# A change to a kernel

A Trainium2 kernel in raw Bass. Each change is traced through the code before it is run; then its result is given, and at the end why.

## The inputs

From the reference program:

~~~python
D_MODEL = 1024
BATCH = 1
SEQ = 256
DEPTH = 2
CTX_LEN = 256
GRID_W = 64
N_EVEN = (DEPTH + 1) // 2
N_ODD = DEPTH // 2
EPS = 1e-6
MLA_HEADS = 8
QK_NOPE = 64
QK_ROPE = 32
QK_HEAD = QK_NOPE + QK_ROPE
V_HEAD = 64
Q_LORA = 384
KV_LORA = 256
ROPE_BASE = 10000.0
Q_BLOCK = 128
FNET_GROUPS = 4
FNET_GROUP_W = 128
FNET_W = FNET_GROUPS * FNET_GROUP_W
CONF_GROUPS = 4
CONF_W = 512
CONF_WIDTH = 31
SC_W = 512
SC_WIDTH = 3
D_FF = -(-8 * D_MODEL // (3 * 256)) * 256
EVEN_KV_END = Q_LORA + KV_LORA + QK_ROPE
EVEN_IN = EVEN_KV_END + FNET_W
EVEN_MIX = MLA_HEADS * V_HEAD + FNET_W
ODD_IN = 2 * CONF_W + 3 * SC_W
ODD_MIX = CONF_W + SC_W
DEPTH_2 = 1
N_MIXERS = 2
N_MOD = 6
NORM_EPS = 1e-6
NA_HEADS = 16
NA_HEAD_DIM = D_MODEL // NA_HEADS
NA_WIN_H = 8
NA_WIN_W = 16
HY_FILTER_WIDTH = 64
HY_EMB_DIM = 33
HY_BANDS = (HY_EMB_DIM - 1) // 2
HY_SHORT_WIDTH = 3
HY_DECAY_TARGET = 1e-2
HY_SHORT_DECAY_PCT = 0.3
HY_LONG_DECAY_PCT = 1.5
D_FF_2 = 2816
FFN_CONV_WIDTH = 3
def setup_inputs(seed=0):
    out = dict(first_inputs(seed))
    for name, value in second_inputs(seed + 1).items():
        if name != "x":
            out[name + "_2"] = value
    return out
def setup_inputs(seed=0):
    import zlib
    import numpy as np
    out = dict(_drawn_inputs(seed))
    spreads = {}
    factors = {'ctx': 4.611,
     'a_q_ln_g': 8.0,
     'a_kv_ln_g': 8.0,
     'a_w_uq': 2.678,
     'a_w_uk': 2.957,
     'a_q_norm_g': 8.0,
     'a_k_norm_g': 8.0,
     'b_conf_dw_b': 8.0,
     'b_conf_ln_g': 7.388,
     'b_conf_ln_b': 8.0,
     'l0_norm1_2': 8.0,
     'l0_na_q_gain_2': 8.0,
     'l0_na_k_gain_2': 8.0,
     'l0_na_rpb_2': 8.0,
     'l0_ffn_conv_b_2': 31.669,
     'l0_norm2_2': 8.0}
    for name, (base, spread) in spreads.items():
        noise = np.random.default_rng([zlib.crc32(name.encode()), seed]).standard_normal(out[name].shape)
        drawn = base * np.exp(spread * noise) if base else spread * noise
        out[name] = jnp.asarray(drawn.astype(out[name].dtype))
    for name, factor in factors.items():
        out[name] = (out[name] * factor).astype(out[name].dtype)
    return out
~~~

## The kernel

This version passes the check below. Parts that the changes do not touch are left out, as marked.

~~~python
import math
from contextlib import ExitStack
import numpy as np
import concourse.bass as bass
from concourse import mybir
P = 128
D = 1024
KT = D // P
T = 256
F_FF = 2816
FT = F_FF // P
EPS = 1e-6
LAYERS = 3
MODS = 6 * KT
MLA_H, NOPE, ROPE_D, QK, VH = 8, 64, 32, 96, 64
QL_T, KVL_T, FN_T = 3, 2, 4
CONF_K, SC_K, CG = 31, 3, 4
NA_H, NA_D, GRID_W, WIN = 16, 64, 64, 16
ROWS = T // GRID_W
# ... lines 20 to 25 stand in the diff
LEAD = 4
PROBS = 3
# ... lines 28 to 35 stand in the diff
W_FF0 = W_OUT0 + KT
W_IN1, N_IN1 = W_FF0 + 3 * FT, 20
W_OUT1 = W_IN1 + N_IN1
# ... lines 39 to 53 left out
RAW_STREAM = [g for g in STREAM if g != STREAM[3]]
# ... lines 55 to 58 left out
def sums_before(g):
    return sum(n < g for n in SUM_GROUPS)
# ... lines 61 to 67 left out
def ada_issue_table():
    at = {RING + 2: 18, RING + 3: 20}
    at.update({14: 21, 17: 23, 18: 25, 19: 28, 20: 30, 21: 37, 22: 38, 23: 39, 24: 40, 25: 44})
    for w0, sums, first, cap in ((W_FF0, FF0_SUMS, 40, 92), (W_FF1, FF1_SUMS, 88, 116)):
# ... lines 72 to 87 left out
def columns(sizes):
    out, at = {}, 0
    for name, n in sizes:
        out[name] = (at, at + n)
        at += n
    return out, at
PARAMS, N_PARAMS = columns([
    ("c", LAYERS * KT * 2), ("ada_b", LAYERS * MODS), ("norm1", LAYERS * KT), ("norm2", LAYERS * KT),
    ("q_ln", QL_T), ("kv_ln", KVL_T), ("q_norm", 1), ("k_norm", 1), ("k_nope", 1),
    ("conf_dw", CG * CONF_K), ("conf_b", CG), ("ln_g", CG), ("ln_b", CG), ("sc_dw", CG * SC_K),
# ... lines 98 to 104 stand in the diff
    + [(("qk", i), 8) for i in range(UNITS)])
SQ_ORDER = (0, 1, 5, 2, 3, 4, 6, 7)
STAT_ORDER = ([("norm", 0), ("norm", 1), "kv", ("mq", 0), ("mq", 1), ("mk", 0), ("mk", 1), ("mk", 2), ("mk", 3), ("norm", 5), ("norm", 2), ("norm", 3), ("conf", 0),
               ("conf", 1),
               ("norm", 4), ("norm", 6)] + [("qk", i) for i in range(UNITS)] + [("norm", 7)])
def constant_table():
    t = np.zeros((P, N_CONSTS), np.float32)
    def put(name, a):
        c0, _ = CONSTS[name]
        t[:a.shape[0], c0:c0 + a.shape[1]] = a
    put("ident", np.eye(P))
    put("ones", np.ones((P, 1)))
    row = np.arange(P)[:, None]
# ... lines 118 to 122 left out
    inv = np.float32(10000.0) ** (-np.arange(per_axis, dtype=np.float32) / np.float32(per_axis))
    n = np.arange(T)
    row, col = (n // GRID_W).astype(np.float32), (n % GRID_W).astype(np.float32)
    ang = np.concatenate([row[:, None] * inv, col[:, None] * inv], axis=1).astype(np.float32)
    cos, sin = np.zeros((P, T), np.float32), np.zeros((P, T), np.float32)
    cos[NOPE:QK] = np.concatenate([np.cos(ang), np.cos(ang)], axis=1).T
    sin[QK:] = np.concatenate([-np.sin(ang), np.sin(ang)], axis=1).T
    put("rope", cos + sin)
    by_tile = lambda a: a.reshape(2, P, ROPE_D).transpose(1, 0, 2).reshape(P, 2 * ROPE_D)
    put("q_cos", by_tile(np.concatenate([np.cos(ang), np.cos(ang)], axis=1)))
    put("q_sin", by_tile(np.concatenate([-np.sin(ang), np.sin(ang)], axis=1)))
    c = np.arange(P)
    w = 2 * np.pi * np.outer(c, c) / P
    put("dft_c", np.concatenate([np.cos(w), np.sin(w)], axis=1))
    w = 2 * np.pi * (np.outer(n, n) % T) / T
# ... lines 138 to 147 stand in the diff
    ALU, ACT, AX = mybir.AluOpType, mybir.ActivationFunctionType, mybir.AxisListType
    MUL, ADD, SUB = ALU.mult, ALU.add, ALU.subtract
    ctx = ExitStack()
    with ctx:
        def sb(name, shape, dt=fp):
            return ctx.enter_context(nc.sbuf_tensor(name, shape, dt))
        def sem(name):
            return ctx.enter_context(nc.semaphore(name))
# ... lines 156 to 158 left out
        a_raw = sb("a_raw", [P, AGRP, BLK])
        xT = sb("xT", [P, KT, T])
        h_hi = sb("h_hi", [P, KT, 2 * T + 2], fr)
        h_lo = sb("h_lo", [P, KT, 2 * T + 2], fr)
# ... lines 163 to 166 left out
        gain = sb("gain", [P, KT])
# ... lines 168 to 173 left out
        o_unit = ada_s[:].rearrange("p (b t) -> p b t", b=2)
# ... lines 175 to 177 left out
        tmp = big[:, 4096:6144].rearrange("p (k t) -> p k t", k=KT)
        keysT = big[:, 0:4096].rearrange("p (h t) -> p h t", h=8)
        querT = big[:, 4096:6144].rearrange("p (h t) -> p h t", h=8)
        vals = sb("vals", [P, 4, D])
        work = sb("work", [P, (PROBS + 4) * 512])
        prob = work[:, 0:PROBS * 512].rearrange("p (b t) -> p b t", b=PROBS)
        probT = work[:, PROBS * 512:].rearrange("p (b e k t) -> p b e k t", b=2, e=2, k=4)
        nmax = sb("nmax", [P, 32])
# ... lines 186 to 192 left out
        bank = [ctx.enter_context(nc.psum_tensor(f"bank{i}", [P, 2 * T], fp)) for i in range(8)]
# ... lines 194 to 196 left out
        def cc(name, lo=0, hi=None):
            c0, c1 = CONSTS[name]
            return con[:, c0 + lo:(c1 if hi is None else c0 + hi)]
        ident, ones = cc("ident"), cc("ones")
# ... lines 201 to 210 left out
        q_cos, q_sin = (cc(name).rearrange("p (t d) -> p t d", t=2) for name in ("q_cos", "q_sin"))
# ... lines 212 to 219 left out
        confp = vals[:, 0:2, :].rearrange("p a b -> p (a b)")[:, 0:CG * 288].rearrange("p (g t) -> p g t", g=CG)
        cacc = vals[:, 2, :].rearrange("p (g t) -> p g t", g=CG)
        ccen = vals[:, 3, :].rearrange("p (g t) -> p g t", g=CG)
        tap = work[:, 1536:1536 + TAP_RING * T].rearrange("p (b t) -> p b t", b=TAP_RING)
        csq = work[:, 512:1536].rearrange("p (g t) -> p g t", g=CG)
        h_whole = ([vals[:, 0:2, :].rearrange("p a b -> p (a b)")[:, 1152 + k * T:1152 + (k + 1) * T] for k in range(3)]
                   + [big[:, 3104:3104 + T]] + [tmp[:, k, :] for k in range(4, KT)])
        scp = big[:, 2048:2048 + CG * 264].rearrange("p (g t) -> p g t", g=CG)
        sacc = big[:, 4096:4096 + CG * T].rearrange("p (g t) -> p g t", g=CG)
        bias = sb("bias", [P, BIASES, GRID_W, DRS])
# ... lines 230 to 240 stand in the diff
        taps = sb("taps", [P, 2, 4])
        SCALED = T + 2
        s_hi = [h_hi[:, k, T:T + SCALED] for k in range(KT)]
        s_lo = [h_lo[:, k, T:T + SCALED] for k in range(KT)]
# ... lines 245 to 248 left out
        first_gate, first_up = (vals[:, 1, e * 512:(e + 1) * 512].rearrange("p (b t) -> p b t", b=2) for e in range(2))
        first_inv_row = vals[:, 2, 0:T]
# ... lines 251 to 254 left out
        a_loaded = [sem(f"a_loaded{i}") for i in range(AGRP)]
        fourth_loaded = [sem(f"fourth_group_loaded{i}") for i in range(AGRP)]
        hi_done, split_done, w_used = sem("w_hi_done"), sem("w_split_done"), sem("w_used")
        a_used = sem("ada_block_used")
        full = [sem(f"bank{i}_full") for i in range(8)]
# ... lines 260 to 267 left out
        ada_summed, sum_mods = sem("ada_block_summed"), sem("summed_mods_ready")
        ctx_summed = sem("ada_block_summed_for_context")
        krsq_ready, kr_taken, rope_ready = sem("rope_sq"), sem("rope_taken"), sem("rope_ready")
        tmp_ready, hhi_ready, hlo_ready = sem("norm_scaled"), sem("h_hi_ready"), sem("h_lo_ready")
# ... lines 272 to 275 left out
        f1_ready, o_hi, o_lo = sem("dft1_ready"), sem("mix_hi"), sem("mix_lo")
# ... lines 277 to 285 left out
        nmax_ready, exp_ready, rinv_ready, pT_ready, pv_done, o_copied, o_normed = (
            sem("nmax_ready"), sem("exp_ready"), sem("row_sums_inverted"), sem("probT_ready"), sem("pv_done"),
            sem("heads_copied"), sem("heads_normed"))
        sg_ready, conf_ready, cen_ready, csq_ready = (
            sem("sigmoid_ready"), sem("gated"), sem("centred"), sem("centred_sq"))
# ... lines 291 to 297 stand in the diff
        pT_other = sem("probT_ready_by_vector")
        dve_seq, act_seq = sem("dve_step"), sem("act_step")
# ... lines 300 to 305 left out
        tiles, last_taken, made_count = {}, [None] * 8, [0] * 8
# ... lines 307 to 315 left out
            place_tile(("sum", name), b, (root_ready, STAT_ORDER.index(name) + 1))
# ... lines 317 to 319 left out
                place_tile(("inv", n), 2, (inv_copied, 1))
# ... lines 321 to 323 left out
                place_tile(("inv", n), n // 2 + 1, (first_inv, n // 2))
                return
            place_stat(("norm", n), 7)
            place_tile(("inv", n), {1: 4, 6: 6}.get(n, 5), (tmp_ready, KT * (n + 1)))
# ... lines 328 to 330 left out
            place_tile(("columns", g), (3, 4)[n % 2] if n < 4 else 6, (mod_ready, n + 1), (ada_turned, n + 1))
# ... lines 332 to 342 left out
        place_tile(("sum", "ql"), 5, (q_biased, 1))
# ... lines 344 to 349 left out
        place_tile("rope", 2, (k_row_copied, 1))
# ... lines 351 to 371 left out
                place_tile((name, "sc", n), (7, 0, 1, 6)[n % 4], (exp_ready, at0 + n + 1))
# ... lines 373 to 391 left out
                place_tile(("inv", 5), 6, (tmp_ready, KT * 6))
# ... lines 393 to 406 left out
        for half in range(2):
            place_tile(("csum", half), 4, (cen_ready, half + 1))
            place_stat(("conf", half), 5)
            place_tile(("inv", "conf", half), 5, (cn_ready, half + 1))
# ... lines 411 to 435 left out
        def write_tile(pe, name):
            b, _, before = tiles[name]
# ... lines 438 to 452 left out
        NORMS = [("x", T, 0, 0, 0), ("c", 0, 1, 0, 0), ("x", 0, 0, 0, 1), ("x", T, 0, 1, 0),
                 ("x", 0, 0, 1, 1), ("c", T, 1, 2, 0), ("x", 0, 0, 2, 0), ("x", T, 0, 2, 1)]
        UPDATES = [0, 0, 1, 2, 3, 4, 4, 5]
# ... lines 456 to 465 left out
        def _(sp):
# ... lines 467 to 473 left out
            def ada_to(n):
                while ada_next[0] < n:
                    m = ada_next[0]
                    s, g = m % AGRP, STREAM[m // AGRP]
                    if g not in RAW_STREAM:
                        sp.dma_start(vals[:, s, :], ada[AGRP * g + s]).then_inc(fourth_loaded[s], 16)
                    else:
                        at = RAW_STREAM.index(g)
                        old = RAW_STREAM[at - 1] if at else -1
                        if old in ROW_GROUPS:
                            sp.wait_ge(a_used, AGRP * row_place(old) + s + 1)
                        elif old >= 0:
                            sp.wait_ge(ada_summed, AGRP * sums_before(old) + s + 1)
                        if g == 34:
                            sp.wait_ge(bias_used, NA_H)
                        sp.dma_start(a_raw[:, s, :], ada[AGRP * g + s]).then_inc(a_loaded[s], 16)
# ... lines 490 to 510 left out
            for pair in range(KT // 2):
                tiles_of = slice(2 * pair, 2 * pair + 2)
# ... lines 513 to 515 left out
        @block.gpsimd
        def _(pool):
            nc.gpsimd.memset(eps[:], EPS).then_inc(const_ready, 1)
# ... lines 519 to 529 stand in the diff
                    pool.wait_ge(*squared(n, k))
                    nc.gpsimd.tensor_tensor(v[:, 0, :], v[:, 0, :], v[:, k, :], ADD).then_inc(added, 1)
                    pooled[0] += 1
# ... lines 533 to 541 stand in the diff
            pool.wait_ge(lsq_ready, QL_T)
            for k in range(1, QL_T):
                if k > 1:
                    pool.wait_ge(latents_added, k - 1)
                nc.gpsimd.tensor_tensor(q_sq[:, 0:T], q_sq[:, 0:T], q_sq[:, k * T:(k + 1) * T], ADD).then_inc(latents_added, 1)
            pool.wait_ge(lsq_ready, QL_T + KVL_T)
            kv_squares = sq.rearrange("p k t -> p (k t)")
            nc.gpsimd.tensor_tensor(kv_squares[:, 0:2 * T], kv_squares[:, 0:2 * T], kv_squares[:, 2 * T:4 * T], ADD)\
# ... lines 550 to 553 left out
            for m, (g, k) in enumerate(POOL_TAPS):
# ... lines 555 to 559 left out
                first = tap[:, (m - 1) % TAP_RING, :] if k == 1 else cacc[:, g, :]
                nc.gpsimd.tensor_tensor(cacc[:, g, :], first, tap[:, m % TAP_RING, :], ADD).then_inc(pool_taps, 1)
                if k == POOL_K - 1:
                    pool.wait_ge(pool_taps, added_to(m))
                    pool.wait_ge(base_ready, POOL_CONV.index(g) + 1)
                    nc.gpsimd.tensor_tensor(cacc[:, g, :], cacc[:, g, :], ccen[:, g, :], ADD).then_inc(pool_taps, 1)
            add_squares(4)
# ... lines 567 to 589 stand in the diff
            hi_next = [0]
            steps = [0]
            def split_hi(w, s, turn):
# ... lines 593 to 595 left out
                nc.scalar.copy(w_hi[:, s, :], w_raw[:, s, :]).then_inc(hi_done, 1)
# ... lines 597 to 607 left out
            def root(name, width, bias=eps):
                b = wait_tile(act, ("sum", name))
# ... lines 610 to 613 left out
            def ada_copy(g):
# ... lines 615 to 617 left out
                nc.scalar.copy(ada_s[:], b[:, :]).then_inc(ada_copied, 1)
            def cond_copy(n, halves=range(2)):
                for half in halves:
                    b = wait_tile(act, ("cond", n, half))
                    nc.scalar.copy(cond_row[n][:, half * 512:(half + 1) * 512], b[:, :]).then_inc(cond_copied, 1)
            def square(n, k):
                src, upd = NORMS[n][0], UPDATES[n]
# ... lines 625 to 636 left out
            def shift(n, k):
                _, c0, col, layer, which = NORMS[n]
                act.wait_ge(tmp_ready, KT * n + k + 1)
                sh = mods[:, layer, 3 * KT * which + k, col:col + 1]
                nc.scalar.activation(h_hi[:, k, c0:c0 + T], tmp[:, k, :], ACT.Identity, bias=sh).then_inc(hhi_ready, 1)
# ... lines 642 to 644 left out
            def scaled_hi(layer, k):
                act.wait_ge(x_updated, 2 * layer * KT + k + 1)
                if k == 0:
                    act.wait_ge(gain_ready, layer + 1)
                    m0 = 3 * KT
                    nc.scalar.copy(h_hi[:, :, 2 * T:2 * T + 2],
                                   mods[:, layer, m0:m0 + KT, 0:1].broadcast_to([P, KT, 2])).then_inc(s_hi_ready, 1)
                nc.scalar.activation(s_hi[k][:, 0:T], xT[:, k, :], ACT.Copy, scale=gain[:, k:k + 1]).then_inc(s_hi_ready, 1)
# ... lines 653 to 672 left out
            def exponential(name, at0, query_scale, n):
                b = wait_tile(act, (name, "sc", n))
# ... lines 675 to 681 stand in the diff
                    if name == "na" and n % 4 == 3:
                        return
                    b = wait_tile(act, (name, "tr", n))
                    j, e = n // 2, n % 2
                    if j >= 2:
                        act.wait_ge(pv_done, at0 + 2 * (j - 1))
                    nc.scalar.copy(probT[:, j % 2, e, :, :], b[:, :].rearrange("p (k q) -> p k q", k=4))\
                        .then_inc(pT_ready, 1)
                def out_copied(p):
                    b = wait_tile(act, (name, "o", p))
                    if p >= 2:
                        act.wait_ge(o_lo, o0 + p - 1)
# ... lines 694 to 700 stand in the diff
                            exponential(name, at0, query_scale, n)
                        if n >= 2:
                            turned(n - 2)
                    if 1 <= j <= LEAD:
                        split_to(w_next + j - 1)
                    if j >= 4 and j % 2 == 0:
                        out_hi(j // 2 - 2)
                    if j >= 3 and j % 2:
                        out_copied(j // 2 - 1)
                for n in (2 * heads - 2, 2 * heads - 1):
                    turned(n)
                out_hi(heads // 2 - 2)
                out_copied(heads // 2 - 1)
                out_hi(heads // 2 - 1)
            def ffn(layer):
                w0, g0 = (W_FF0, W_FF1, W_FF2)[layer], FT * layer
                split_to(w0 + LEAD - 1)
                def turn(i, splits_on=True, more=True):
# ... lines 719 to 723 left out
                    def activate(s):
                        b = tiles[("up", layer, s)][0]
                        if layer < 2:
                            act.wait_ge(w_used, 6 * i + (w0 + 2 * s + 2))
                            nc.scalar.activation(act_f[:, s, :], bank[b][:, 0:T], ACT.Silu).then_inc(ff_act, 1)
                        else:
                            act.wait_ge(pads_ready, 1)
                            act.wait_ge(up_normed, 4 * i + (2 * s + 1))
                            nc.scalar.activation(gpad[:, s, 1:T + 1], gate_scaled[:, s, :], ACT.Identity,
                                                 bias=shift_cols[:, s:s + 1]).then_inc(ff_pad, 1)
# ... lines 734 to 737 left out
                    def high(s):
                        act.wait_ge(ff_mul, 2 * i + (g0 + s + 3))
                        nc.scalar.copy(g_hi[:, s, :], gate_f[:, s, :]).then_inc(ff_hi, 1)
# ... lines 741 to 760 left out
                    b = wait_tile(act, ("inv", 7))
# ... lines 762 to 774 left out
                    b = wait_tile(act, ("inv", n))
# ... lines 776 to 944 left out
            def tap_products(n):
                for m in range(made[0], made[0] + n):
                    g, k = POOL_TAPS[m]
                    src, wk = confp[:, g, 1 + k:1 + k + T], pc("conf_dw", CONF_K * g + k)
# ... lines 949 to 958 left out
            for j in range(N_IN1):
# ... lines 960 to 972 left out
                elif 8 <= j < 16 and j % 2 == 0:
# ... lines 974 to 976 left out
                    nc.scalar.copy(sgate[:, g % 2, :], b[:, 0:T]).then_inc(scc_ready, 1)
# ... lines 978 to 981 left out
                if j >= 16:
                    g = j - 16
                    act.wait_ge(sc_out, g + 1)
                    nc.scalar.copy(h_hi[:, 4 + g, 0:T], sacc[:, g, :]).then_inc(o_hi, 1)
# ... lines 986 to 990 left out
            for half in range(2):
# ... lines 992 to 995 left out
                for g in (2 * half, 2 * half + 1):
                    act.wait_ge(conf_out, g + 1)
                    nc.scalar.copy(h_hi[:, g, 0:T], cacc[:, g, :]).then_inc(o_hi, 1)
# ... lines 999 to 1010 left out
            def row_root(i):
                c0, c1 = STATS["qk", i]
                act.wait_ge(rows_summed, i + 1)
                nc.scalar.activation(stat[:, c0:c1], stat[:, c0:c1], ACT.Sqrt, bias=(eps if i < 8 else eps_h)[:],
                                     scale=1.0 / NA_D if i < 8 else 1.0).then_inc(root_ready, 1)
# ... lines 1016 to 1021 stand in the diff
            def value_copy(half, t):
                b = wait_tile(act, ("v2", half, t))
                nc.scalar.copy(vals[:, t, half * 512:(half + 1) * 512], b[:, :]).then_inc(v_ready, 1)
# ... lines 1025 to 1045 left out
        def _(dve):
            lo_next = [0]
            seq = [0]
            def step(ins):
                seq[0] += 1
                ins.then_inc(dve_seq, 1)
                dve.wait_ge(dve_seq, seq[0])
# ... lines 1053 to 1062 left out
            def ada_take(g):
                dve.wait_ge(ada_turned, row_place(g) + 1)
                at = PARAMS["ada_b"][0]
                mflat = mods[:].rearrange("p l m c -> p (l m) c")
                dst, b = mflat[:, AGRP * g:AGRP * (g + 1), :], par[:, at + AGRP * g:at + AGRP * (g + 1)]
                bank_of = bank[tiles["columns", g][0]]
# ... lines 1069 to 1110 left out
            def norm_gain(n):
                src, c0, col, layer, which = NORMS[n]
                m0 = 3 * KT * which
# ... lines 1114 to 1129 left out
            def scaled_lo(layer, k):
                if k == 0:
                    dve.wait_ge(s_hi_ready, (KT + 1) * layer + 1)
                    m0 = 3 * KT
                    nc.vector.tensor_tensor(h_lo[:, :, 2 * T:2 * T + 2],
                                            mods[:, layer, m0:m0 + KT, 0:1].broadcast_to([P, KT, 2]),
                                            h_hi[:, :, 2 * T:2 * T + 2].bitcast(fp), SUB).then_inc(s_lo_ready, 1)
                dve.wait_ge(s_hi_ready, (KT + 1) * layer + k + 2)
                nc.vector.scalar_tensor_tensor(out=s_lo[k][:, 0:T], in0=xT[:, k, :], scalar=gain[:, k:k + 1],
                                               in1=s_hi[k][:, 0:T].bitcast(fp), op0=MUL, op1=SUB).then_inc(s_lo_ready, 1)
            def scale(n, k):
                v = ctxT if NORMS[n][0] == "c" else xT
                if n in (2, 4):
                    dve.wait_ge(first_inv, n // 2)
# ... lines 1144 to 1151 stand in the diff
                dve.wait_ge(hhi_ready, KT * n + k + 1)
                nc.vector.scalar_tensor_tensor(
                    out=h_lo[:, k, c0:c0 + T], in0=tmp[:, k, :], scalar=mods[:, layer, m0 + k, col:col + 1],
                    in1=h_hi[:, k, c0:c0 + T].bitcast(fp), op0=ADD, op1=SUB).then_inc(hlo_ready, 1)
# ... lines 1156 to 1165 left out
            def first_gain(k0):
                step(nc.vector.scalar_tensor_tensor(
                    out=gain[:, k0:k0 + 4], in0=mods[:, 0, KT + k0:KT + k0 + 4, 0], scalar=1.0,
                    in1=pc("norm1", k0, 4), op0=ADD, op1=MUL))
            def biased_maxima(n0):
                added_at = {}
# ... lines 1172 to 1193 stand in the diff
                c = STATS["mq", 0][0] + row_of(n)
                nc.vector.tensor_tensor(nmax[:, n:n + 1], nmax[:, n:n + 1], stat[:, c:c + 1], MUL)\
                    .then_inc(nmax_ready, 1)
            def attention(name, heads, at0, o0, w_next):
                def turned(n):
                    b = wait_tile(dve, (name, "tr", n))
                    j, e = n // 2, n % 2
                    if j >= 2:
                        dve.wait_ge(pv_done, at0 + 2 * (j - 1))
                    nc.vector.tensor_copy(probT[:, j % 2, e, :, :], b[:, :].rearrange("p (k q) -> p k q", k=4))\
                        .then_inc(pT_other, 1)
                def row_sums(p):
                    dve.wait_ge(exp_ready, at0 + 4 * (p + 1))
                    nc.vector.reciprocal(rinv[:, 4 * p:4 * (p + 1)], rsum[:, 4 * p:4 * (p + 1)]).then_inc(rinv_ready, 1)
                def out_normed(p):
                    b = wait_tile(dve, (name, "o", p))
                    dve.wait_ge(o_copied, at0 // 4 + p + 1)
                    nc.vector.tensor_tensor(o_unit[:, p % 2, :], o_unit[:, p % 2, :], b[:, T:2 * T], MUL).then_inc(o_normed, 1)
                def out_lo(p):
# ... lines 1213 to 1220 stand in the diff
                    if name == "na" and j >= 2 and j % 2 == 0:
                        turned(2 * j - 1)
                    if name == "na" and j + 1 < heads:
# ... lines 1224 to 1243 left out
            def project_out(layer, w0):
# ... lines 1245 to 1250 left out
                for j in range(KT):
# ... lines 1252 to 1254 left out
                    nc.vector.scalar_tensor_tensor(out=xT[:, j, :], in0=b[:, 0:T],
                                                   scalar=mods[:, layer, 2 * KT + j, 0:1], in1=xT[:, j, :],
                                                   op0=MUL, op1=ADD).then_inc(x_updated, 1)
# ... lines 1258 to 1271 left out
            def ffn(layer):
# ... lines 1273 to 1276 left out
                def turn(i, splits_on=True, more=True):
                    first, final = (isinstance(i, int) and i == n for n in (0, FT // 2 - 1))
# ... lines 1279 to 1290 left out
                    def convolve(s):
                        normed(s, 0)
                        at = PARAMS["ff_conv"][0]
# ... lines 1294 to 1476 left out
            def query_lo(k):
                src = bank[tiles["in0", k][0]][:, 0:T] if k < 2 else q_raw
# ... lines 1479 to 1489 left out
                    b = wait_tile(dve, ("sum", "ql"))
# ... lines 1491 to 1563 left out
            def key_scale(t):
# ... lines 1565 to 1574 left out
                rope = k_row[:, 4 + t * ROPE_D:4 + (t + 1) * ROPE_D].unsqueeze(1).unsqueeze(1).broadcast_to([P, 2, 4, ROPE_D])
# ... lines 1576 to 1580 left out
            b = wait_tile(dve, "rope")
# ... lines 1582 to 1608 left out
            def conv_taps(n):
                for g, k in tap_list[taps_done[0]:taps_done[0] + n]:
                    src = confp[:, g, 1 + k:1 + k + T]
# ... lines 1612 to 1628 left out
            def conv_base(g):
                acc = bank[6][:, 0:T]
                for k in range(POOL_K, CONF_K):
                    src = confp[:, g, 1 + k:1 + k + T]
# ... lines 1633 to 1646 left out
            def short_conv(g):
# ... lines 1648 to 1650 left out
                for k in range(SC_K):
                    src = scp[:, g, k:k + T]
# ... lines 1653 to 1670 left out
            def conf_normed(half):
                g = 2 * half
                inv = wait_tile(dve, ("inv", "conf", half))
# ... lines 1674 to 1766 left out
        def _(pe):
# ... lines 1768 to 1775 left out
            def ada_rows(g, ks=range(KT)):
# ... lines 1777 to 1782 left out
                for k in ks:
                    s, part = k // 2, k % 4
# ... lines 1785 to 1795 left out
                b = write_tile(pe, ("columns", g))
                pe.wait_ge(ada_copied, row_place(g) + 1)
                for m in range(AGRP):
                    ins = nc.tensor.matmul(b[:, 2 * m:2 * m + 2], ada_s[:, m * P:(m + 1) * P], cc("of_cond"),
                                           start=True, stop=True)
# ... lines 1801 to 1803 left out
                b = write_tile(pe, ("sum", name))
# ... lines 1805 to 1824 left out
            def norm_sums(n, part=slice(None)):
                order = sum_order(n)
                b = bank[tiles["sum", ("norm", n)][0]]
                for k in order[part]:
                    if k == order[0]:
                        write_tile(pe, ("sum", ("norm", n)))
# ... lines 1831 to 1884 left out
            def scores(name, rows, j):
                for n in (2 * j, 2 * j + 1):
# ... lines 1887 to 1893 stand in the diff
                    b = write_tile(pe, (name, "tr", n))
                    pe.wait_ge(exp_ready, at0 + n + 1)
                    for kt in range(4):
                        ins = nc.tensor.transpose(b[:, kt * P:(kt + 1) * P], prob[:, n % PROBS, kt * P:(kt + 1) * P],
                                                  ident)
                    ins.then_inc(full_of((name, "tr", n)), 1)
                def weigh(j):
                    p, t = j // 2, j % 2
                    if j == 0:
                        pe.wait_ge(v_ready, values_ready)
                    pe.wait_ge(*turned_by(name, at0, 2 * j))
                    pe.wait_ge(*turned_by(name, at0, 2 * j + 1))
# ... lines 1906 to 1913 stand in the diff
                        pe.wait_ge(rinv_ready, at0 // 4 + p + 1)
                        for n in range(4):
                            e, t = n % 2, n // 2
                            ins = nc.tensor.matmul(b[e * VH:(e + 1) * VH, T + t * P:T + (t + 1) * P],
                                                   rinv[:, 4 * p + n:4 * p + n + 1].broadcast_to([P, VH]), ident,
                                                   start=True, stop=True)
                        ins.then_inc(full_of((name, "o", p)), 1)
                for j in range(begun, 2):
                    scores(name, rows, j)
                for j in range(heads):
                    turn(2 * j)
                    turn(2 * j + 1)
                    if j + 2 < heads:
                        if name == "mla":
                            pe.wait_ge(head_ready, 2 * ((j + 2) // 2) + 2)
                        elif j == 0:
                            pe.wait_ge(head_ready, MLA_H + UNITS)
                        scores(name, rows, j + 2)
                    if j:
                        weigh(j - 1)
                weigh(heads - 1)
# ... lines 1935 to 1969 left out
            def project_out(layer, w0):
                def mixed_ready(k):
                    return (o_lo, 8 * layer + (1 + (k if layer == 2 else (k + 4) % KT)))
                if layer == 1:
                    project_two_branches(w0, mixed_ready)
                    first = 6
                else:
                    order = list(range(KT)) if layer == 2 else [4, 5, 6, 7, 0, 1, 2, 3]
                    first = 2 if layer == 2 else 4
# ... lines 1979 to 2139 left out
                    ins = nc.tensor.matmul(b[:, t * T:(t + 1) * T], fu[:, g, t * P:(t + 1) * P], cc("dft_c"),
                                           start=True, stop=True)
# ... lines 2142 to 2166 left out
            def latent_products(name, w):
                split_ready(w)
                pe.wait_ge(llo_ready, QL_T + KVL_T)
                for t in range(4):
                    b = write_tile(pe, (name, t))
                    for k in range(KVL_T):
                        at = (2 * k + t // 2, T + (t % 2) * P)
# ... lines 2174 to 2178 left out
                b = write_tile(pe, "rope")
                pe.wait_ge(krsq_ready, 1)
                for t in range(4):
                    nc.tensor.matmul(b[:, t:t + 1], kr_sq[:, t * P:(t + 1) * P], cc("of_rope", 0, 1), start=True, stop=True)
# ... lines 2183 to 2259 left out
            def qkv_block(w, ts, part, release=True, after=None):
                split_ready(w)
                for e in range(2):
# ... lines 2263 to 2266 left out
                    for n, (name, t) in enumerate(ts):
                        if k == 0:
                            write_tile(pe, name)
                        at = slice((t + 2) % 4 * P, ((t + 2) % 4 + 1) * P)
# ... lines 2271 to 2305 left out
            def head_rows(h):
                rows = slice((h % 2) * NA_D, (h % 2 + 1) * NA_D)
                return querT[rows, h // 2, :], keysT[rows, h // 2, :]
            for s in range(20, N_QKV):
                if s >= 22:
                    pe.wait_ge(head_ready, MLA_H + 10)
# ... lines 2312 to 2318 stand in the diff
    w = np.zeros((N_W, P, BLK), np.float32)
    def across(at, m, tiles=None):
        n = m.shape[1] // P
        w[at:at + n] = m.reshape(KT, P, n, P).transpose(2, 1, 0, 3).reshape(n, P, BLK)
    def ffn(at, w1, w3, w2):
        b = w[at:at + 3 * FT].reshape(FT // 2, 6, P, BLK)
# ... lines 2325 to 2329 left out
        if at == W_FF2:
            n = np.arange(3 * FT).reshape(FT // 2, 6)
            order = [n[0, :5]] + [np.r_[n[t, 0:2], n[t - 1, 5], n[t, 2:5]] for t in range(1, FT // 2)] + [n[-1, 5:]]
# ... lines 2333 to 2344 left out
        return np.stack([u.reshape(D, 4, P), v.reshape(D, 4, P)], axis=2).reshape(D, 8 * P)
    across(W_IN1, np.concatenate([woven(gate, a), woven(scc, sx), sb_], axis=1))
# ... lines 2347 to 2359 left out
    sums = m.reshape(LAYERS, D, MODS // AGRP, AGRP, P).transpose(0, 2, 3, 4, 1).reshape(N_A // AGRP, AGRP, P, BLK)
# ... lines 2361 to 2364 left out
def pack_params(i):
    t = np.zeros((P, N_PARAMS), np.float32)
    def put(name, a):
        c0, c1 = PARAMS[name]
        assert a.shape[1] == c1 - c0, name
        t[:a.shape[0], c0:c1] = a
# ... lines 2371 to 2384 left out
    put("k_nope", np.tile(i["a_k_norm_g"][0][:NOPE], 2)[:, None])
# ... lines 2386 to 2390 left out
    put("na_q", np.tile(i["l0_na_q_gain_2"], 2)[:, None])
    put("na_k", np.tile(i["l0_na_k_gain_2"], 2)[:, None])
# ... lines 2393 to 2417 left out
~~~

## The check

Each version is built for the chip and then run in the instruction-level simulator with its race detector on. The run must end, and the outputs must be finite and agree with the reference within bounds. A version can fail by a data race, a semaphore race, a deadlock, NaN or inf, wrong values, a read of memory that it has not written, or a refusal by the build. The simulator fills memory that was never written with NaN and refuses most reads of bytes that still belong to an earlier tile.

## Change 1, to the kernel above

~~~diff
--- before.py
+++ after.py
@@ -20,6 +20,8 @@
 TOEP = 2 * GRID_W - 1
 DRS = 2 * ROWS - 1
 MASKED = -1e30
+NEAR = GRID_W // 2 + WIN // 2
+RAW_COLS = NEAR + WIN // 2
 BLK = KT * P
 RING = 6
 AGRP = 4
@@ -28,8 +30,9 @@
 POOL_CONV = (0, 2)
 TAP_RING = 8
 BIASES = 4
-IN_ADA = 9
-BIAS_HOMES = BIASES + IN_ADA
+RAW_EARLY, RAW_LATE = 2, 6
+HOMES_EARLY, HOMES_LATE = 3, 6
+BIAS_HOMES = HOMES_EARLY + HOMES_LATE
 W_IN0, N_IN0 = 0, 10
 W_UQ, N_UQ = 10, 3
 W_UK, W_UV, W_OUT0 = 13, 14, 15
@@ -98,7 +101,7 @@
     ("na_q", 1), ("na_k", 1), ("q_gain", 1), ("k_gain", 1), ("ff_conv", FT * 4)])
 N_SELECT = 142
 CONSTS, N_CONSTS = columns([
-    ("ident", P), ("ones", 1), ("of_pair", 2), ("of_rope", MLA_H), ("of_query", 1), ("of_cond", 2), ("rope", T), ("dft_c", 2 * P), ("dft_n", 2 * 2 * T), ("mask", GRID_W), ("q_cos", 2 * ROPE_D), ("q_sin", 2 * ROPE_D)])
+    ("ident", P), ("ones", 1), ("of_pair", 2), ("of_rope", MLA_H), ("of_query", 1), ("of_cond", 2), ("rope", T), ("dft_c", 2 * P), ("dft_n", 2 * 2 * T), ("mask", 2 * NEAR), ("q_cos", 2 * ROPE_D), ("q_sin", 2 * ROPE_D)])
 STATS, N_STAT = columns(
     [(("norm", n), 2) for n in range(8)] + [("kv", 4), ("ql", 2)]
     + [(("mq", t), MLA_H) for t in range(2)] + [(("mk", t), MLA_H) for t in range(4)] + [ (("conf", 0), CG), (("conf", 1), CG)]
@@ -138,10 +141,13 @@
     norm = 1.0 / math.sqrt(T * P)
     both = np.stack([np.cos(w) * norm, -np.sin(w) * norm])
     put("dft_n", both.reshape(2, 2, P, T).transpose(2, 0, 1, 3).reshape(P, 4 * T))
-    q = np.arange(P) % GRID_W
-    k = np.arange(GRID_W)
-    first = np.clip(q - WIN // 2, 0, GRID_W - WIN)[:, None]
-    put("mask", np.where((k >= first) & (k < first + WIN), 0.0, MASKED))
+    masks = []
+    for half in range(2):
+        q = GRID_W - 1 - (np.arange(P) // ROWS + GRID_W // 2 * half)
+        k = GRID_W - 1 - (np.arange(NEAR) + (GRID_W - NEAR) * half)
+        first = np.clip(q - WIN // 2, 0, GRID_W - WIN)[:, None]
+        masks.append(np.where((k >= first) & (k < first + WIN), 0.0, MASKED))
+    put("mask", np.concatenate(masks, axis=1))
     return t
 def program(nc, weights, ada, xt_in, ctx1_in, ctx2_in, params_in, consts_in, rpb_in, out_t):
     fp, fr = mybir.dt.float32, mybir.dt.float32r
@@ -230,11 +236,27 @@
         cond_row = [bias[:].rearrange("p b c d -> p (b c d)")[:, 0:D], cc("dft_n")]
         ctx_row, pair_out = work[:, 1024:2048], work[:, 2048:3072]
         cond_row.append(ctx_row)
-        in_ada = a_raw[:].rearrange("p s b -> p (s b)")[:, 0:IN_ADA * GRID_W * DRS]\
-            .rearrange("p (h c d) -> p h c d", h=IN_ADA, c=GRID_W)
-        def bias_of(h):
-            s = h % BIAS_HOMES
-            return bias[:, s] if s < BIASES else in_ada[:, s - BIASES]
+        flat_bias, flat_ada = bias[:].rearrange("p b c d -> p (b c d)"), a_raw[:].rearrange("p s b -> p (s b)")
+        def raw_slot(h):
+            return h % RAW_EARLY if h < HOMES_EARLY else RAW_EARLY + (h - HOMES_EARLY) % RAW_LATE
+        def raw_loads(h):
+            return sum(raw_slot(g) == raw_slot(h) for g in range(h + 1))
+        def raw_of(h):
+            n = raw_slot(h)
+            v, at = (flat_bias, n) if n < RAW_EARLY else (flat_ada, n - RAW_EARLY)
+            return v[:, at * RAW_COLS * DRS:(at + 1) * RAW_COLS * DRS]
+        def bias_of(h, t):
+            n = h % BIAS_HOMES
+            v, at = ((flat_bias, RAW_EARLY * RAW_COLS * DRS + n * 2 * NEAR * ROWS) if n < HOMES_EARLY else
+                     (flat_ada, RAW_LATE * RAW_COLS * DRS + (n - HOMES_EARLY) * 2 * NEAR * ROWS))
+            return v[:, at + t * NEAR * ROWS:at + (t + 1) * NEAR * ROWS]
+        def key_span(name, n):
+            if name == "mla":
+                return slice(0, 2 * T)
+            return slice(0, 3 * P + (NEAR - GRID_W // 2) * ROWS) if n // 2 % 2 == 0 else \
+                slice(P - (NEAR - GRID_W // 2) * ROWS, 4 * P)
+        by_rows = lambda a: a.rearrange("p (r c) -> p r c", r=ROWS)
+        by_cols = lambda a: a.rearrange("p (c r) -> p r c", r=ROWS)
         nsq = work[:, 0:1024].rearrange("p (b t) -> p b t", b=2)
         rows_of = work[:, 1024:3072].rearrange("p (b t) -> p b t", b=4)
         gpad = vals[:, 0, 0:2 * (T + 2)].rearrange("p (b t) -> p b t", b=2)
@@ -291,7 +313,7 @@
         whole_ready = sem("h_whole_ready")
         conv_done, base_ready = sem("conv_group_done"), sem("conv_base_ready")
         cn_ready, conf_out, scc_ready, sc_out = sem("conf_normed"), sem("conf_silu"), sem("scc_ready"), sem("short_out")
-        b_loaded = [sem(f"bias_loaded{i}") for i in range(BIAS_HOMES)]
+        b_loaded = [sem(f"bias_loaded{i}") for i in range(RAW_EARLY + RAW_LATE)]
         bias_ready, bias_used = sem("bias_masked"), sem("bias_used")
         ff_act, ff_mul, ff_hi, ff_lo = sem("ff_activated"), sem("ff_product"), sem("ff_hi"), sem("ff_lo")
         ff_pad, ff_cv = sem("ff_padded"), sem("ff_convolved")
@@ -519,11 +541,12 @@
             nc.gpsimd.memset(eps_q[:], QK * EPS).then_inc(const_ready, 1)
             nc.gpsimd.memset(eps_h[:], NA_D * EPS).then_inc(const_ready, 1)
             def load_bias(h):
-                if h >= BIAS_HOMES:
-                    pool.wait_ge(bias_used, h - (BIAS_HOMES - 1))
-                src = bass.AP(rpb_in.tensor, h * TOEP * DRS + (GRID_W - 1) * DRS,
-                              [[1, 2], [-DRS, GRID_W], [1, GRID_W * DRS]])
-                pool.dma_start(bias_of(h).rearrange("p c d -> p (c d)"), src).then_inc(b_loaded[h % BIAS_HOMES], 16)
+                if raw_loads(h) > 1:
+                    before = max(g for g in range(h) if raw_slot(g) == raw_slot(h))
+                    pool.wait_ge(bias_ready, 2 * (before + 1))
+                src = bass.AP(rpb_in.tensor, h * TOEP * DRS + (GRID_W - NEAR) * DRS,
+                              [[DRS, GRID_W // 2], [1, ROWS], [1, RAW_COLS * DRS]])
+                pool.dma_start(raw_of(h), src).then_inc(b_loaded[raw_slot(h)], 16)
             def add_squares(n):
                 v = sq_of(n)
                 for k in range(1, POOLED[n]):
@@ -533,9 +556,16 @@
                     if k + 1 < POOLED[n]:
                         pool.wait_ge(added, pooled[0])
             def mask_bias(h):
-                pool.wait_ge(b_loaded[h % BIAS_HOMES], 16 * (h // BIAS_HOMES + 1))
-                nc.gpsimd.tensor_tensor(bias_of(h), bias_of(h), cc("mask").unsqueeze(2).broadcast_to([P, GRID_W, DRS]),
-                                        ADD).then_inc(bias_ready, 1)
+                pool.wait_ge(b_loaded[raw_slot(h)], 16 * raw_loads(h))
+                if h >= BIAS_HOMES:
+                    pool.wait_ge(bias_used, h - (BIAS_HOMES - 1))
+                for t in range(2):
+                    c0 = WIN // 2 * t
+                    nc.gpsimd.tensor_tensor(
+                        bias_of(h, t).rearrange("p (c r) -> p c r", r=ROWS),
+                        raw_of(h).rearrange("p (c d) -> p c d", d=DRS)[:, c0:c0 + NEAR, 0:ROWS][:, ::-1, ::-1],
+                        cc("mask", t * NEAR, (t + 1) * NEAR).unsqueeze(2).broadcast_to([P, NEAR, ROWS]), ADD)\
+                        .then_inc(bias_ready, 1)
             pooled = [0]
             add_squares(0)
             add_squares(1)
@@ -567,23 +597,23 @@
             add_squares(6)
             pool.wait_ge(s_tab, 16)
             pool.wait_ge(ada_summed, AGRP * sums_before(24))
-            for h in range(BIASES):
+            for h in range(RAW_EARLY):
                 load_bias(h)
-            for h in range(BIASES):
+            mask_bias(0)
+            load_bias(2)
+            mask_bias(1)
+            mask_bias(2)
+            pool.wait_ge(ada_summed, AGRP * sums_before(34))
+            for h in range(HOMES_EARLY, HOMES_EARLY + RAW_LATE):
+                load_bias(h)
+            for h in range(HOMES_EARLY, NA_H):
                 mask_bias(h)
-            pool.wait_ge(ada_summed, AGRP * sums_before(34))
-            for h in range(BIASES, BIAS_HOMES):
-                load_bias(h)
-            for h in range(BIASES, BIAS_HOMES):
-                mask_bias(h)
-            for h in range(BIAS_HOMES, NA_H):
-                load_bias(h)
-            for h in range(BIAS_HOMES, NA_H):
-                mask_bias(h)
+                if h + RAW_LATE < NA_H:
+                    load_bias(h + RAW_LATE)
             for p in range(NA_H // 2 - 1):
                 pool.wait_ge(o_hi, 16 + p + 1)
-                nc.gpsimd.tensor_tensor(h_lo[:, p, 0:T], o_unit[:, p % 2, :], h_hi[:, p, 0:T].bitcast(fp), SUB)\
-                    .then_inc(o_lo, 1)
+                nc.gpsimd.tensor_tensor(by_rows(h_lo[:, p, 0:T]), by_cols(o_unit[:, p % 2, :])[:, :, ::-1],
+                                        by_rows(h_hi[:, p, 0:T].bitcast(fp)), SUB).then_inc(o_lo, 1)
             add_squares(7)
         @block.scalar
         def _(act):
@@ -675,7 +705,8 @@
                 act.wait_ge(nmax_ready, at0 + n + 1)
                 if n >= PROBS:
                     act.wait_ge(full_of((name, "tr", n - PROBS)), tiles[name, "tr", n - PROBS][1][1])
-                nc.scalar.activation(prob[:, n % PROBS, :], b[:, :], ACT.Exp, bias=nmax[:, n:n + 1],
+                at = key_span(name, n)
+                nc.scalar.activation(prob[:, n % PROBS, at], b[:, at], ACT.Exp, bias=nmax[:, n:n + 1],
                                      scale=query_scale(n), accum_out=rsum[:, n:n + 1]).then_inc(exp_ready, 1)
             def attention(name, heads, at0, o0, query_scale, w_next, begun=0):
                 def turned(n):
@@ -694,7 +725,10 @@
                     nc.scalar.copy(o_unit[:, p % 2, :], b[:, 0:T]).then_inc(o_copied, 1)
                 def out_hi(p):
                     act.wait_ge(o_normed, at0 // 4 + p + 1)
-                    nc.scalar.copy(h_hi[:, p, 0:T], o_unit[:, p % 2, :]).then_inc(o_hi, 1)
+                    if name == "na":
+                        nc.scalar.copy(by_rows(h_hi[:, p, 0:T]), by_cols(o_unit[:, p % 2, :])[:, :, ::-1]).then_inc(o_hi, 1)
+                    else:
+                        nc.scalar.copy(h_hi[:, p, 0:T], o_unit[:, p % 2, :]).then_inc(o_hi, 1)
                 for j in range(heads):
                     for n in (2 * j, 2 * j + 1):
                         if n >= begun:
@@ -1016,6 +1050,8 @@
             def head_copy(i):
                 b = wait_tile(act, ("qt", i))
                 half, t = (i // 4, i % 4) if i < 8 else ((i - 8) // 2, i % 2)
+                if i < 8:
+                    t = (1, 2, 0, 3)[t]
                 dst = (keysT if i < 8 else querT)[:, 4 * half:4 * half + 4, t * P:(t + 1) * P]
                 nc.scalar.activation(dst, b[:, :].rearrange("p (f t) -> p f t", f=4), ACT.Copy,
                                      scale=pc("na_k" if i < 8 else "na_q")).then_inc(head_ready, 1)
@@ -1144,8 +1180,12 @@
                     inv = first_inv_row
                 else:
                     inv = wait_tile(dve, ("inv", n))[:, 0:T]
-                nc.vector.scalar_tensor_tensor(out=tmp[:, k, :], in0=v[:, k, :], scalar=gain[:, k:k + 1],
-                                               in1=inv, op0=MUL, op1=MUL).then_inc(tmp_ready, 1)
+                if n == 6:
+                    out, v, inv = by_cols(tmp[:, k, :]), by_rows(v[:, k, :])[:, :, ::-1], by_rows(inv)[:, :, ::-1]
+                else:
+                    out, v = tmp[:, k, :], v[:, k, :]
+                nc.vector.scalar_tensor_tensor(out=out, in0=v, scalar=gain[:, k:k + 1], in1=inv, op0=MUL, op1=MUL)\
+                    .then_inc(tmp_ready, 1)
             def shift_low(n, k):
                 src, c0, col, layer, which = NORMS[n]
                 m0 = 3 * KT * which
@@ -1172,22 +1212,20 @@
                 for n in (n0, n0 + 1):
                     b = wait_tile(dve, ("na", "sc", n))
                     h, t = 2 * (n // 4) + n % 2, n // 2 % 2
-                    if t == 0:
-                        dve.wait_ge(bias_ready, h + 1)
-                    m0 = 3 + 2 * t
-                    nc.vector.tensor_tensor(
-                        b[:, T:2 * T].rearrange("p (r c) -> p r c", r=ROWS),
-                        b[:, T:2 * T].rearrange("p (r c) -> p r c", r=ROWS),
-                        bias_of(h)[:, :, m0 - ROWS + 1:m0 + 1][:, :, ::-1].rearrange("p c r -> p r c"), ADD)\
-                        .then_inc(dve_seq, 1)
-                    seq[0] += 1
+                    dve.wait_ge(bias_ready, 2 * h + t + 1)
+                    at = key_span("na", n)
+                    near = bias_of(h, t)
+                    first = P - at.start
+                    for local, part in ((b[:, at.start:P], near[:, 0:first]), (b[:, 3 * P:at.stop], near[:, first:])):
+                        nc.vector.tensor_tensor(local, local, part, ADD).then_inc(dve_seq, 1)
+                        seq[0] += 1
                     added_at[n] = seq[0]
                 for n in (n0, n0 + 1):
                     dve.wait_ge(dve_seq, added_at[n])
                     if n // 2 % 2 == 1:
                         dve.sem_inc(bias_used, 1)
-                    nc.vector.tensor_reduce(nmax[:, n:n + 1], bank[tiles["na", "sc", n][0]][:, :], AX.X, ALU.max, negate=True)\
-                        .then_inc(nmax_ready, 1)
+                    nc.vector.tensor_reduce(nmax[:, n:n + 1], bank[tiles["na", "sc", n][0]][:, key_span("na", n)], AX.X,
+                                            ALU.max, negate=True).then_inc(nmax_ready, 1)
             def maximum(name, n):
                 b = wait_tile(dve, (name, "sc", n))
                 step(nc.vector.tensor_reduce(nmax[:, n:n + 1], b[:, :], AX.X, ALU.max, negate=True))
@@ -1213,8 +1251,12 @@
                     dve.wait_ge(o_hi, o0 + p + 1)
                     if name == "na":
                         dve.wait_ge(o_lo, o0 + p)
-                    nc.vector.tensor_tensor(h_lo[:, p, 0:T], o_unit[:, p % 2, :], h_hi[:, p, 0:T].bitcast(fp), SUB)\
-                        .then_inc(o_lo, 1)
+                    if name == "na":
+                        nc.vector.tensor_tensor(by_rows(h_lo[:, p, 0:T]), by_cols(o_unit[:, p % 2, :])[:, :, ::-1],
+                                                by_rows(h_hi[:, p, 0:T].bitcast(fp)), SUB).then_inc(o_lo, 1)
+                    else:
+                        nc.vector.tensor_tensor(h_lo[:, p, 0:T], o_unit[:, p % 2, :], h_hi[:, p, 0:T].bitcast(fp), SUB)\
+                            .then_inc(o_lo, 1)
                 if name == "na":
                     biased_maxima(0)
                 for j in range(heads):
@@ -1887,7 +1929,8 @@
                     b = write_tile(pe, (name, "sc", n))
                     q, k = rows(2 * (j // 2) + n % 2)
                     t = j % 2
-                    nc.tensor.matmul(b[:, :], q[:, t * P:(t + 1) * P], k, start=True, stop=True)\
+                    at = key_span(name, n)
+                    nc.tensor.matmul(b[:, at], q[:, t * P:(t + 1) * P], k[:, at], start=True, stop=True)\
                         .then_inc(full_of((name, "sc", n)), 1)
             def attention(name, heads, at0, rows, values, values_ready, begun):
                 def turn(n):
@@ -1906,8 +1949,11 @@
                     b = write_tile(pe, (name, "o", p)) if t == 0 else bank[tiles[(name, "o", p)][0]]
                     for kt in range(4):
                         for e in range(2):
-                            ins = nc.tensor.matmul(b[e * VH:(e + 1) * VH, t * P:(t + 1) * P], values(2 * p + e, kt),
-                                                   probT[:, j % 2, e, kt, :], start=(kt == 0), stop=(kt == 3))
+                            at = key_span(name, 2 * j)
+                            keys = slice(max(at.start - kt * P, 0), min(at.stop - kt * P, P))
+                            ins = nc.tensor.matmul(b[e * VH:(e + 1) * VH, t * P:(t + 1) * P],
+                                                   values(2 * p + e, kt)[keys], probT[keys, j % 2, e, kt, :],
+                                                   start=(kt == 0), stop=(kt == 3))
                             if kt == 3:
                                 ins.then_inc(pv_done, 1)
                     if t == 1:
@@ -2312,7 +2358,7 @@
                     scores("na", head_rows, s - 22)
                 qkv_block(W_QKV + s, [(("v2", 1, t), t) for t in range(4)], s - 20)
                 turn_rows(s)
-            attention("na", NA_H, 16, head_rows, lambda h, kt: vals[:, kt, h * NA_D:(h + 1) * NA_D], 12, 2)
+            attention("na", NA_H, 16, head_rows, lambda h, kt: vals[:, (2, 0, 1, 3)[kt], h * NA_D:(h + 1) * NA_D], 12, 2)
             project_out(2, W_OUT2)
             ffn(2)
 def pack_weights(i):
~~~

### Trace

1. Hunks in order.
- `NEAR` = 40, `RAW_COLS` = 48; `BIAS_HOMES` = 9; `mask` grows to 80 columns, one mask per query half.
- `raw_of`, `bias_of`: new views of `bias` and `a_raw`; `key_span` gives a slice of key columns, `by_rows` and `by_cols` rearrange tokens.
- `b_loaded` has 8 semaphores.
- `load_bias`, `mask_bias` and their Pool order: `bias_ready` counts 2 per head, the `bias_used` wait moves.
- Pool, ACT and DVE output copies undo a token permutation.
- `exponential`, `biased_maxima`, `scores` use `key_span`.
- `head_copy` reorders key tiles; `scale` permutes norm 6.
- `weigh` slices operand partitions; values take order (2, 0, 1, 3).

2. Space. `bias` holds 4·64·7 = 1792 floats; raw 2·336 = 672 plus homes 3·320 = 960 gives 1632. `a_raw` holds 4096; 6·336 + 6·320 = 3936. Both fit. The DMA source's last offset within a head is 168 + 31·7 + 3 + 335 = 723, below 127·7 = 889.

3. Permutation. `scale` with `n == 6` writes position 4c' + r from grid row r, column 63 − c'. The output copy `by_cols(o_unit)[:, :, ::-1]` reads position 4(63 − c) + r into row r, column c, the inverse. `qkv_block` uses `(t + 2) % 4` and norm 5 sits at `T`, so tiles 0, 1 are context and 2, 3 local. The map (1, 2, 0, 3) puts local tiles at positions 0 and 3; values (2, 0, 1, 3) match. How the queries are picked is left out.

4. Spans. For t = 0 the span is 0:416, local keys c' 0..31 at 0:128 and c' 32..39 at 384:416; `first` = 128, `near` splits 128 + 32. For t = 1 it is 96:512, c' 24..63, split 32 + 128. Is any window cut off? Query c' = 31 is column 32, window 24..39, c' 24..39: inside. Query c' = 32 is column 31, window 23..38, c' 25..40: inside.

5. Bias index. The old code read column entry 63 + kc − qc and row entry 3 + qr − kr. Now partition (cq, r), key (ck, kr) reads column 24 + cq + 8t + 39 − ck = 63 + cq − ck + 8t and row r + 3 − kr. With qc = 63 − (cq + 32t) and kc = 63 − (ck + 24t), kc − qc = cq − ck + 8t. The two agree, and the mask uses the same q and k.

6. Raw slots: heads 0, 1, 2 take 0, 1, 0; heads 3..8 take 2..7; 9..14 take 2..7 again; 15 takes 2. `load_bias(2)` waits `bias_ready` ≥ 2, both reads of head 0. `load_bias(9)` waits 8, after `mask_bias(3)`. `load_bias(15)` waits 20, and `mask_bias(15)` waits `b_loaded[2]` ≥ 48. One DMA per semaphore is in flight at a time. `mask_bias(9)` overwrites home 0 after `bias_used` ≥ 1; increments come at n = 2, 3, 6, 7, …, in head order, each after `dve.wait_ge(dve_seq, added_at[n])`. The SP line `sp.wait_ge(bias_used, NA_H)` still guards the refill of `a_raw`.

7. Can Pool's later wait close a cycle? `mask_bias(15)` needs `bias_used` ≥ 7 before Pool gives any `o_lo` of this attention. The seventh increment is at n = 14 (2, 3, 6, 7, 10, 11, 14). ACT first needs that `o_lo` in `out_copied(2)`, at j = 7, after `exponential` 14 and 15. The increment precedes the reduce that gives `nmax_ready` for n = 14, and it comes after the adds of n = 14 and 15, which need the biases of heads 6 and 7, both masked before Pool's first `bias_used` wait. Where DVE calls `out_lo` is left out. The printed lines form no cycle.

8. Stale columns. `turn` transposes all 512 columns of `prob`, while Exp now writes 0:416 or 96:512. The rest was written by the "mla" exponentials and later users of `work`, and PE still waits `exp_ready`. `weigh` drops these rows through `keys`. In the score bank, the adds, reduce and Exp stay inside `at`, which the matmul wrote.

9. `keys` by hand. t = 0: kt 0..2 give 0:128, kt = 3 gives 0:32. t = 1: kt = 0 gives 96:128, the rest 0:128. The Trainium skill, "TensorE: Matmul & The Clock Gate", takes the row tile from the operands' start partition and allows 0, 32, 64 or 96; both operands start alike, so 96 is legal. It also states that matmuls on different row groups run concurrently, a few nanoseconds apart.

10. Do two row tiles write one bank? `b` for t = 1 is `bank[tiles[(name, "o", p)][0]]`, the bank of t = 0. `weigh(2p)` ends with two 32-row matmuls on row tile 0, into partitions 0:64 and 64:128, columns 0:128. `weigh(2p + 1)` starts with two on row tile 96, the same partitions, columns 128:256. The Trainium skill, "PSUM — Partial Sum Buffer", says different row tiles may not access one bank at once, that software must synchronise them, and that such writes into one bank and quadrant raised the collision error. Disjoint columns do not help.

11. Does a wait order them? At t = 1, `weigh(j)` waits only `turned_by` for 2j and 2j + 1 before its matmuls on `probT`. Those copies wait for the transposes and `pv_done` ≥ `at0 + 2 * (j - 1)`, which covers `weigh(j - 2)`. For p = 0: `turned(2)` has j = 1 and no `pv_done` wait, and `turn(2)`, `turn(3)` are issued ahead of `weigh(0)`. For p = 7: `turned(30)` waits `at0 + 28`, whereas `weigh(14)` brings the count to `at0 + 30`. No semaphore places `weigh(2p)` before `weigh(2p + 1)`. For p = 0..6 full-array transposes stand between the two in the queue. For p = 7 the loop ends with `weigh(14)` and `weigh(heads - 1)` follows directly: row tile 0, row tile 0, row tile 96, into one bank, with no matmul between. Before the change every such matmul used all 128 rows, so this hazard is new.

12. Remaining places. The reversed views have two free dimensions and leave the partition dimension alone. Pool's operands are all in SBUF; `scale` has one PSUM input, as do the bias adds. `start=(kt == 0)` at t = 1 clears the bank's bits after the t = 0 group has ended, as before.

13. Weighing. Space, indices, semaphore counts and values close. The open fault is in steps 10 and 11: writes from row tiles 0 and 96 into the same output bank and quadrants with nothing ordering them, back to back for the last pair of heads. A refusal of the operand start at 96 would come earlier, but step 9 finds it legal. The forecast is a PSUM bank conflict reported as a data race; a pass would need queue order to count as enough across row tiles.

Verdict before the run: it fails with a data race (chance of passing: 36 in 100).

### Result

The version failed with a data race.

~~~text
PsumBankConflict: PSUM bank conflict (core 0): PE WRITE(bank4) and the earlier PE WRITE(bank4) both use PSUM bank 4, partitions 0-31, and nothing orders them: the earlier instruction is PE instruction #5148 and engine PE is only synchronized with PE instructions through #5139. PSUM collision: two Tensor Engine matmuls from different row tiles (stationary operands at SBUF partitions 0 and 96, tiling mode 32x64) write the same PSUM bank quadrant (partitions 0-63 and 0-63) without ordering. The PE array runs different row tiles of one tiling mode concurrently; on trn2 this is NRT error 1004 (PSUM_COLLISION) at 4 or more fp32 columns per matmul and silently wrong sums at 1-2 columns.
Prior Instruction I-10249 :  PE Matmult out=[dt.float32@bank4_set:[[512, 64], [1, 128]]] in=[dt.float32@work_set+1920:[[3584, 32], [1, 128]], dt.float32@vals_set+3072:[[4096, 32], [1, 64]]] start_tensor_calc=False stop_tensor_calc=True tile_size=(32, 64) tile_position=(0, 0)  update:S[pv_done]++1
Current Instruction I-10269 :  PE Matmult wait:S[probT_ready_by_vector]>=1 out=[dt.float32@bank4_set+128:[[512, 64], [1, 128]]] in=[dt.float32@work_set+346624:[[3584, 32], [1, 128]], dt.float32@vals_set+395264:[[4096, 32], [1, 64]]] start_tensor_calc=True stop_tensor_calc=False tile_size=(32, 64) tile_position=(96, 0) 
~~~

## Trying a fix

Steps 10 and 11 found it. In `bank4`, I-10249 is the `kt` = 3 matmul of `weigh(0)` at tile position 0, and I-10269 the `kt` = 0 matmul of `weigh(1)` at 96. Its wait on `probT_ready_by_vector` orders neither write. PE needs a completion wait between the halves.

~~~diff
--- before.py
+++ after.py
@@ -1947,4 +1947,6 @@
                     pe.wait_ge(*turned_by(name, at0, 2 * j))
                     pe.wait_ge(*turned_by(name, at0, 2 * j + 1))
+                    if name == "na" and t == 1:
+                        pe.wait_ge(pv_done, at0 + 2 * j)
                     b = write_tile(pe, (name, "o", p)) if t == 0 else bank[tiles[(name, "o", p)][0]]
                     for kt in range(4):
~~~

Each `weigh` gives `pv_done` two increments, so `at0 + 2 * j` is reached only when both `kt` = 3 matmuls of `weigh(j - 1)` have completed. They are already queued, so the wait cannot deadlock, and later increments follow it on PE. Inside `weigh` at `t` = 1, row tile 96 is followed by 128-row matmuls, a different tiling mode, which the message does not name. That and later, still unreached code are the remaining risks. Chance of passing: 74 in 100.

The patched version passed the check.

The run confirms that the wait removes the reported conflict and that nothing behind it fails in the simulator; the patched version was not run on a chip. It cures the fault, because PE now waits for both closing matmuls of one half before the next half writes the bank. It gives up only the possible overlap of the two halves and keeps all of the change. The printed code shows no other place to mend.

## Why change 1 failed

The rule that decides stands in the message and in the Trainium skill, "PSUM — Partial Sum Buffer": different row tiles of one tiling mode must not write one bank quadrant unsynchronised. Before the change every matmul on `probT` used all 128 rows, one row tile, so queue order sufficed.

On a chip such writes raise error 1004 when they overlap. Whether the transposes queued between this pair prevent overlap was not run; for p = 7 no matmul separates them.

The trace in hindsight. Steps 10 and 11 decided it. The pair in the message belongs to p = 0, not the back-to-back p = 7 that step 13 stressed: the transposes that step 11 noted between the two do not count as ordering. The build accepted the operand start at 96 (step 9), and queue order was not enough. Steps 3 and 7 rested on left-out lines (query selection, the `out_lo` call); the patched version keeps that code and passed, which settles both for the simulator.

To carry over. When a change slices a matmul's operands to fewer partitions, list the start partition of each matmul that writes one PSUM bank; where two matmuls of one tiling mode come from different row tiles and write the same quadrants, find the semaphore wait, direct or through another engine, or the explicit drain, that places the later one after the earlier one's completion.
